# A change to a kernel

A Trainium2 kernel in raw Bass. Each change is traced through the code before it is run; then its result is given, and at the end why.

## The inputs

From the reference program:

~~~python
D_MODEL = 1024
BATCH = 1
SEQ = 1024
DEPTH = 2
DEC_BATCH = 8
DEC_SEQ = 1
PAST_LEN = 1024
PAGE_SIZE = 128
HEAD_DIM = 64
N_A_HEADS = 8
A_WIDTH = N_A_HEADS * HEAD_DIM
N_Q_HEADS = 8
N_KV_HEADS = 2
GQA_GROUP = N_Q_HEADS // N_KV_HEADS
B_WIDTH = N_Q_HEADS * HEAD_DIM
KV_WIDTH = N_KV_HEADS * HEAD_DIM
MIX_WIDTH = A_WIDTH + B_WIDTH
DECAY_LORA = 64
AAA_LORA = 64
GATE_LORA = 160
A_PROJ = 3 * A_WIDTH + DECAY_LORA + AAA_LORA + GATE_LORA
B_PROJ = B_WIDTH + 2 * KV_WIDTH
IN_PROJ = A_PROJ + B_PROJ
WINDOW = 128
BLOCK = WINDOW
WIN_BUF = min(WINDOW, PAST_LEN)
D_FF = -(-8 * D_MODEL // (3 * 256)) * 256
ROPE_THETA = 10000.0
NORM_EPS = 1e-5
LNX_EPS = 64e-5
ATTN_SCALE = HEAD_DIM ** -0.5
kernel_name = "hybrid_rwkv7_swa_sink_decoder_step"
F32 = jnp.float32
~~~

The reference program's inputs, by name, type and shape:

~~~text
x_prompt: float32 [1, 1024, 1024]
x_sample: float32 [8, 1, 1024]
state_rwkv: float32 [2, 8, 8, 64, 64]
state_shift: float32 [2, 8, 1824]
cache_k_win: float32 [2, 8, 128, 2, 64]
cache_v_win: float32 [2, 8, 128, 2, 64]
attn_norm: float32 [2, 1024]
w_in: float32 [2, 1024, 2592]
mu: float32 [2, 1824]
w0: float32 [2, 512]
w_decay_up: float32 [2, 64, 512]
a0: float32 [2, 512]
w_a_up: float32 [2, 64, 512]
w_g_up: float32 [2, 160, 512]
k_k: float32 [2, 512]
k_a: float32 [2, 512]
r_k: float32 [2, 8, 64]
lnx_g: float32 [2, 512]
lnx_b: float32 [2, 512]
sinks: float32 [2, 8]
w_out: float32 [2, 1024, 1024]
ffn_norm: float32 [2, 1024]
w_gate: float32 [2, 1024, 2816]
w_up: float32 [2, 1024, 2816]
w_down: float32 [2, 2816, 1024]
final_norm: float32 [1024]
~~~

## The kernel

This version passes the check below. Parts that the changes do not touch are left out, as marked.

~~~python
from contextlib import ExitStack
import numpy as np
import concourse.bass as bass
from concourse import mybir
F32 = mybir.dt.float32
F32R = mybir.dt.float32r
ALU = mybir.AluOpType
ACT = mybir.ActivationFunctionType
AX = mybir.AxisListType
L = 2
DM = 1024
KT = DM // 128
# ... lines 13 to 37 left out
ENGINES = ("tensor", "vector", "scalar", "pool")
# ... lines 39 to 56 left out
        self.at, self.per_round = {}, {}
class Count:
# ... lines 59 to 74 left out
    def step(self, name=None, ahead=0):
        self.load(self.own, name, ahead)
        return 1
    def also(self, name):
        self.steps.at[self.l, name] = self.total(self.own)
    def mine(self):
        return self.total(self.own)
    def at(self, name, back=0):
        return self.steps.known[0][self.l - back, name] if self.steps.known else 1
# ... lines 84 to 88 left out
    def step(self, name=None):
        self.n += 1
        self.steps.at[self.own, self.n] = None
        self.steps.per_round[self.own] = max(self.n, self.steps.per_round.get(self.own, 0))
        if name is not None:
            self.steps.at[self.own, name] = self.n
        return 1
# ... lines 96 to 98 left out
    at, per_round = steps.known
# ... lines 100 to 120 left out
EX = PJ + NIN * T
TOTAL = (END - BASE) // 4
RING = TOTAL - 9 * U
FIXED = RING - NCST - 160
def program(nc, d, steps):
    with ExitStack() as ctx:
        fence = ctx.enter_context(nc.sbuf_tensor("fence", [128, (nc.sbuf_bytes_remaining - 64) // 4], F32))
        del fence
        at = lambda name, n, off, dt=F32: nc.alloc_sbuf_tensor_at(name, [128, n], dt, offset=BASE + 4 * off)
# ... lines 130 to 139 left out
        bank = [ctx.enter_context(nc.psum_tensor(f"bank{i}", [128, 512], F32)) for i in range(8)]
# ... lines 141 to 181 left out
        QT = PJ + 15 * T
# ... lines 183 to 196 left out
        Tt = at("c_Tt", 4096, QT)[:, :].rearrange("p (f k n t) -> p f k n t", f=2, k=4, n=8)
# ... lines 198 to 200 left out
        NX = at("c_NX", 4096, EX)[:, :].rearrange("p (f b s) -> p f b s", f=2, b=32)
# ... lines 202 to 219 left out
        elim = [at(f"c_N{f}", 1024, RING + 4608 + 2304 * f) for f in range(2)]
        inv = [at(f"c_T{f}", 1024, RING + 5632 + 2304 * f) for f in range(2)]
        prod = [at(f"c_NT{f}", 256, RING + 6656 + 2304 * f) for f in range(2)]
        lo, hi = slice(0, 64), slice(64, 128)
        HEAD = (lo, hi)
# ... lines 225 to 234 left out
        ta, tb = ([at(f"d_t{n}_{q}", 512, off + 512 * n)[:, :].rearrange("p (b i) -> p b i", b=8) for n in range(3)]
# ... lines 236 to 247 left out
        TOKENS = (slice(0, 128), slice(128, 256), slice(CW - 128, CW))
        BY_TOKEN = slice(CW, CW + 3)
        out_order = lambda k, c: 2 * k + c if c < 2 else 2 * KT + TURN.index(k)
        out_at = lambda i: divmod(i, 2) if i < 2 * KT else (TURN[i - 2 * KT], 2)
        sem = lambda n: ctx.enter_context(nc.semaphore(n))
        tensor_steps, vector_steps, scalar_steps, pool_steps = (sem(n + "_steps") for n in ENGINES)
# ... lines 254 to 276 left out
        cs = lambda c: slice(c * CW, (c + 1) * CW)
        tk = lambda n: slice(n * CH, (n + 1) * CH)
# ... lines 279 to 281 left out
        def _(eng):
            e = Count(steps, "const_in")
            def fill_dma(l, k, wait=True):
                g, s, _ = unit_of(l, k)
# ... lines 286 to 302 left out
            for l in e.layers(L):
# ... lines 304 to 315 left out
                for k in range(6, NIN):
                    if k == 9:
                        eng.wait_ge(vector_steps, e.at("rq_add42"))
                        for h in range(2):
                            eng.dma_start(ks[HEAD[1 - h], :], proj[HEAD[h], 19, :]).then_inc(keys_in, e.load("keys_in", "keys_in" if h else None))
# ... lines 321 to 333 left out
                for k in range(4):
                    eng.wait_ge(scalar_steps, e.at(f"att_high{k}"))
                    eng.dma_start(kept_tile("att_high_keep", k), att_tmp[:, :].bitcast(F32)).then_inc(att_high_out, e.load("att_high_out", f"att_high_out{k}"))
                    eng.wait_ge(pool_steps, e.at(f"att_low{k}"))
# ... lines 338 to 364 left out
                eng.wait_ge(pool_steps, e.at("out_low13"))
                eng.dma_start(x[:, 4:8, 0:2 * CW], kept[:, 4:8, 0:2 * CW]).then_inc(x_back[4], e.load("x_back4", "x_back4"))
                for k in range(NIN + 3, UL + 3 if l < L - 1 else UL):
# ... lines 368 to 370 left out
                    if k == NIN + 9:
                        eng.wait_ge(pool_steps, e.at("out_low23"))
# ... lines 373 to 397 left out
        def _(eng):
            e = Count(steps, "pool")
            eng.sem_inc(pool_steps, CREDIT)
            def fill_low(l, k):
                g, s, _ = unit_of(l, k)
# ... lines 403 to 406 left out
            for l in e.layers(L):
                def att_low(k):
                    eng.wait_ge(scalar_steps, e.at(f"att_high{k}"))
                    v = proj[:, 15 + k, :]
                    eng.tensor_tensor(v.bitcast(F32R), v, att_tmp[:, :].bitcast(F32), ALU.subtract).then_inc(pool_steps, e.step(f"att_low{k}"))
                def k_squared(o):
# ... lines 413 to 417 left out
                    eng.tensor_tensor(ksq[o % 2][:, :], proj[:, 4 + o, :], proj[:, 4 + o, :], ALU.mult).then_inc(pool_steps, e.step(f"ksq{o}"))
# ... lines 419 to 433 left out
                eng.memset(lw[:, :, :, 0], 0.0).then_inc(pool_steps, e.step("lw_zero"))
                eng.dma_start(hh[:, 4:8, :], d["att_high_keep"].rearrange("p (k t) -> p k t", k=4)).then_inc(att_high_back, e.load("att_high_back", "att_high_back"))
                eng.wait_ge(vector_steps, e.at("b0"))
                eng.wait_ge(tensor_steps, e.at("kk_spread0"))
                for f in range(2):
                    eng.memset(inv[f][:, :], 0.0).then_inc(pool_steps, e.step())
                eng.wait_ge(pool_steps, e.mine())
                for f in range(2):
                    eng.memset(inv[f][:, 0:1024:33], 1.0).then_inc(pool_steps, e.step(f"unit{f}"))
                eng.wait_ge(shift_out, e.at("shift_out"))
                eng.wait_ge(scalar_steps, e.at("exp_down0"))
# ... lines 445 to 454 stand in the diff
                    eng.tensor_tensor(hl[:, o, cs(c)], proj[:, 4 + o, cs(c)], hh[:, o, cs(c)].bitcast(F32), ALU.subtract).then_inc(pool_steps, e.step(f"out_low{c}{o}"))
                kept_low = d["att_keep"].rearrange("p (k t) -> p k t", k=4)
                for c in range(NC3):
                    eng.wait_ge(tensor_steps, e.at(f"bkt{11 + 2 * c}"))
                    eng.dma_start(hl[:, 4:8, cs(c)], kept_low[:, :, cs(c)]).then_inc(att_back[c], e.load(f"att_back{c}", f"att_back{c}"))
                    if c == 0:
                        for o in range(4):
                            out_low(c, o)
                eng.sem_inc(pool_idle, 1)
# ... lines 464 to 475 left out
            for c in range(NC3):
                for k in range(1, KT):
                    eng.wait_ge(scalar_steps, e.at(f"nf_sq{c}{k}"))
                    if k > 1:
                        eng.wait_ge(pool_steps, e.mine())
                    eng.tensor_tensor(acc[:, c, :], acc[:, c, :] if k > 1 else sq[:, 0, :], sq[:, k, :], ALU.add).then_inc(pool_steps, e.step(f"nf_sum{c}{k}"))
        @block.scalar
        def _(eng):
# ... lines 484 to 486 left out
            def fill_high(l, k, used=None, back=0):
                _, s, loaded = unit_of(l, k)
# ... lines 489 to 491 left out
                eng.copy(wh[s][:, :], raw[s][:, :]).then_inc(w_high, 1)
# ... lines 493 to 504 left out
            for l in e.layers(L):
                def high(c):
                    if l:
                        eng.wait_ge(tensor_steps, e.at(f"ff{NR - 1}_u1{c}", back=1))
                    elif c:
# ... lines 510 to 551 left out
                def att_probs(i):
# ... lines 553 to 556 left out
                    eng.copy(pT[i % 2][:, 2:4, w0:2, :], bank[3][:, :].rearrange("p (j w t) -> p j w t", j=2, w=2)[:, :, w0:2, :]
                             ).then_inc(scalar_steps, e.step(f"a_ptc_high{i}"))
                def att_put(i):
                    n, g = divmod(i, 2)
                    eng.wait_ge(tensor_steps, e.at(f"a_pv{i}"))
                    eng.copy(proj[:, 15 + 2 * g:17 + 2 * g, n * WIN:n * WIN + WIN], bank[4][:, 0:256].rearrange("p (k t) -> p k t", k=2)
                             ).then_inc(scalar_steps, e.step(f"a_put{i}"))
                def att_slot(s):
# ... lines 565 to 571 left out
                    if s == DEC_QZ:
                        eng.wait_ge(tensor_steps, e.at("d_qz"))
                        eng.copy(qz[:, :], bank[1][:, 0:64]).then_inc(scalar_steps, e.step("d_qz_c"))
                        eng.wait_ge(window_in, e.at("window_in"))
                        eng.copy(Kw[:, :, 127], proj[:, 19, NP_:T]).then_inc(scalar_steps, e.step("k_new"))
                        eng.copy(Vw[:, :, 127], proj[:, 20, NP_:T]).then_inc(scalar_steps, e.step("v_new"))
                    if s == DEC_VT:
# ... lines 579 to 582 left out
                        for q in range(2):
                            eng.wait_ge(tensor_steps, e.at(f"d_vt{q}"))
                            eng.copy(VwT[:, 4 * q:4 * q + 4, :], bank[4 + q][:, :].rearrange("p (b t) -> p b t", b=4)).then_inc(scalar_steps, e.step(f"d_vtc{q}"))
                    if s == DEC_PT:
                        eng.wait_ge(tensor_steps, e.at("d_pt"))
                        eng.copy(pTd[:, :], bank[0][:, 0:64]).then_inc(scalar_steps, e.step("d_ptc"))
                    if s == DEC_PV:
                        eng.wait_ge(tensor_steps, e.at("d_pv"))
                        eng.copy(ov[:, :], bank[1][:, 0:64]).then_inc(scalar_steps, e.step("d_ov"))
                    if s == DEC_PLACE:
                        eng.wait_ge(tensor_steps, e.at("d_place"))
                        eng.copy(proj[:, 15:19, NP_:T], bank[0][:, 0:32].rearrange("p (k t) -> p k t", k=4)).then_inc(scalar_steps, e.step("att_dec"))
                    if s in HIGH_AT:
                        k = HIGH_AT[s]
                        if k:
                            eng.wait_ge(att_high_out, e.at(f"att_high_out{k - 1}"))
                            eng.wait_ge(pool_steps, e.at(f"att_low{k - 1}"))
                        else:
                            eng.wait_ge(scalar_steps, e.at("att_dec"))
                        eng.copy(att_tmp[:, :], proj[:, 15 + k, :]).then_inc(scalar_steps, e.step(f"att_high{k}"))
# ... lines 603 to 611 left out
                for u in range(NIN):
                    k = ORDER[u]
                    for c in range(NC3):
                        if (u, c) == (6, 1):
                            for q in range(2):
                                eng.wait_ge(tensor_steps, e.at(f"a_vt{q}"))
                                eng.copy(vT[:, 4 * q:4 * q + 4, :], bank[4 + q][:, :].rearrange("p (n d) -> p n d", n=4)).then_inc(scalar_steps, e.step(f"a_vtc{q}"))
                        if u >= ATT_UNIT:
                            att_slot(slot_of(u, c))
                    if k < 15:
                        eng.wait_ge(vector_steps, e.at(f"win_ev{u}{NC3 - 1}"))
                        eng.copy(raw9[:, k, :], proj[:, k, NP_ - 1:T]).then_inc(scalar_steps, e.step("raw9_last" if u == NIN - 1 else f"raw9_{k}"))
                    if u + 3 < NIN:
                        fill_high(l, u + 3, used=f"win_mm{u}2")
                eng.wait_ge(pool_steps, e.at("lw_zero"))
# ... lines 627 to 629 left out
                def lora(i):
# ... lines 631 to 644 left out
                    eng.wait_ge(scalar_steps, e.mine())
# ... lines 646 to 648 left out
                lora(2)
                lora(3)
                for o in PAIRS:
                    eng.wait_ge(vector_steps, e.at(f"log_sum{o}"))
                    a(e2_flat[:, o, :], lw_flat[:, o, :], ACT.Exp, scale=CDEC).then_inc(scalar_steps, e.step(f"exp_up{o}"))
                    eng.wait_ge(scalar_steps, e.mine())
                    a(lw_flat[:, o, :], lw_flat[:, o, :], ACT.Exp, scale=-CDEC).then_inc(scalar_steps, e.step(f"exp_down{o}"))
                a(wdec, lwd, ACT.Exp, scale=-CDEC).then_inc(scalar_steps, e.step("wdec"))
                eng.wait_ge(vector_steps, e.at("b_dec"))
                for f in range(2):
# ... lines 659 to 665 stand in the diff
                for i in range(4 * NC3):
                    eng.wait_ge(tensor_steps, e.at(f"gate{i}"))
                    eng.copy(proj[:, 4 + i % 4, cs(i // 4)], bank[3 + i % 5][:, 0:CW]).then_inc(scalar_steps, e.step(f"gate_ev{i}"))
                def values(n):
                    eng.wait_ge(tensor_steps, e.at(f"vt{n // 2}"))
                    if n > 1:
                        eng.wait_ge(tensor_steps, e.at(f"y{n - 2}"))
                    if n % 2:
                        eng.wait_ge(vector_steps, e.at(f"y_bv{n // 2}"))
                    rows = k_rows[n % 2]
                    eng.copy(AV[n % 2][rows], bank[3][rows, :].rearrange("p (k e t) -> p e k t", k=4, e=2)).then_inc(scalar_steps, e.step(f"v_ev{n}"))
                def keys(n):
# ... lines 678 to 680 left out
                    eng.copy(BKT, bank[2][:, :].rearrange("p (k t) -> p k t", k=4)).then_inc(scalar_steps, e.step(f"bk_ev{n}"))
                def corner(n, h, w):
                    rows, f = slice(64 * h, 64 * h + 32), n // 8
                    if w == 0:
                        eng.wait_ge(tensor_steps, e.at(f"z{n}_{h}"))
                        eng.copy(Zs[rows, n % 2, :], bank[7][rows, 256:384]).then_inc(scalar_steps, e.step(f"z_ev{n}_{h}"))
                    else:
                        eng.wait_ge(tensor_steps, e.at(f"t21_{n}_{h}"))
                        eng.copy(Tt[rows, f, :, n % 8, 32:64], bank[7][rows, 384:512].rearrange("p (k t) -> p k t", k=4)
                                 ).then_inc(scalar_steps, e.step(f"t21_ev{n}_{h}"))
# ... lines 691 to 698 left out
                def out_high(c, o):
                    eng.copy(hh[:, o, cs(c)], proj[:, 4 + o, cs(c)]).then_inc(scalar_steps, e.step(f"out_high{c}{o}"))
                a(yss[:, 0:1], eps_lnx, ACT.Sqrt).then_inc(scalar_steps, e.step("root_table"))
                eng.wait_ge(pool_steps, e.at("S_zero"))
# ... lines 703 to 709 left out
                for n in range(NCH):
                    bh = b_rows[n % 2]
                    for h in range(2):
                        eng.wait_ge(tensor_steps, e.at(f"s1_{n}"))
                        eng.copy(SA0[HEAD[h]], bank[4 + h][HEAD[h], 0:256].rearrange("p (k t) -> p k t", k=4)).then_inc(scalar_steps, e.step(f"sa0_{n}_{h}"))
# ... lines 715 to 720 left out
                    for h in range(2):
                        eng.wait_ge(tensor_steps, e.at(f"s2_{n}"))
                        eng.copy(AV[n % 2][bh, h], bank[6 + h][bh, 0:256].rearrange("p (k t) -> p k t", k=4)).then_inc(scalar_steps, e.step(f"sa_{n}_{h}"))
# ... lines 724 to 738 left out
                    of_head = yt[n // 2 % 5][HEAD[n % 2], :].rearrange("p (k h i) -> p h k i", k=4, h=2)
                    for h in range(2):
                        eng.copy(of_head[:, h], bank[1 if h else 5 - n % 2][HEAD[n % 2], 0:256].rearrange("p (k i) -> p k i", k=4)
# ... lines 742 to 754 left out
                def square(k, c):
# ... lines 756 to 759 left out
                    elif p > 1:
# ... lines 761 to 780 left out
                def mid_high(i, j, c):
# ... lines 782 to 784 left out
                    eng.copy(mh[:, j, cs(c)], midf[:, c, :]).then_inc(scalar_steps, e.step(f"ff{i}_high{j}{c}"))
# ... lines 786 to 828 left out
            for c in range(NC3):
                for k in range(KT):
                    eng.wait_ge(vector_steps, e.at(f"ff{NR - 1}_add{c}{k}", back=1))
                    if c:
                        eng.wait_ge(pool_steps, e.at(f"nf_sum{c - 1}{max(k, 1)}"))
# ... lines 834 to 838 left out
        def _(eng):
# ... lines 840 to 859 left out
            for l in e.layers(L):
# ... lines 861 to 863 left out
                if l == 0:
                    for c in range(NC3):
                        for k in range(KT):
                            if c == 0 and k % 2 == 0:
                                eng.wait_ge(x_first[k // 2], e.at(f"x_first{k // 2}"))
                            elif c and k == 0:
                                eng.wait_ge(x_in[c], e.at(f"x_in{c}"))
                            low(0, c, k)
                def sums(c):
                    for k in range(1, KT):
                        eng.wait_ge(scalar_steps, e.at(f"n1_sq{c}{k}"))
                        if k > 1:
                            eng.wait_ge(vector_steps, e.mine())
# ... lines 877 to 894 left out
                def edges(first, last, name):
                    w = slice(first, last)
                    mu = par[:, PAR["mu"] + first:PAR["mu"] + last]
                    eng.wait_ge(vector_steps, e.mine())
# ... lines 899 to 901 left out
                    eng.wait_ge(vector_steps, e.mine())
                    tt(proj[:, w, 0], proj[:, w, 0], dif[:, w], ALU.subtract).then_inc(vector_steps, e.step())
                    tt(edge[:, w], edge[:, w], bcast(mu, 2, 8), ALU.mult).then_inc(vector_steps, e.step())
                    eng.wait_ge(vector_steps, e.mine())
                    tt(proj[:, w, NP_:T], raw9[:, w, 1:9], edge[:, w], ALU.add).then_inc(vector_steps, e.step(name))
                def rope(p, c):
# ... lines 908 to 911 left out
                    if i:
                        eng.wait_ge(vector_steps, e.mine())
# ... lines 914 to 919 left out
                def att_denominator(i):
# ... lines 921 to 923 left out
                    eng.wait_ge(vector_steps, e.mine())
                    eng.reciprocal(st(i, 5), st(i, 3)).then_inc(vector_steps, e.step(f"a_recip{i}"))
                    eng.wait_ge(vector_steps, e.mine())
                    v = sm[i % 4][:, 0, k0:256]
                    ts(v, v, st(i, 5, 1), None, ALU.mult).then_inc(vector_steps, e.step(f"a_scaled_low{i}"))
                def att_scores(i):
# ... lines 930 to 938 left out
                    eng.wait_ge(vector_steps, e.mine())
                    eng.tensor_reduce(st(i, 0), sm[i % 4][:, :, k0:256], AX.X, ALU.max).then_inc(vector_steps, e.step())
                    eng.wait_ge(vector_steps, e.mine())
                    tt(st(i, 0), st(i, 0), sink_of(i), ALU.max).then_inc(vector_steps, e.step())
                    eng.wait_ge(vector_steps, e.mine())
# ... lines 944 to 954 left out
                def dec_scores():
                    eng.wait_ge(vector_steps, e.mine())
# ... lines 957 to 959 left out
                    eng.wait_ge(vector_steps, e.mine())
                    eng.tensor_reduce(dm, smd[0:8], AX.X, ALU.max).then_inc(vector_steps, e.step())
                    eng.wait_ge(vector_steps, e.mine())
                    ts(dm, dm, par[0:8, PAR["sinkcol"]:PAR["sinkcol"] + 1], None, ALU.max).then_inc(vector_steps, e.step())
                    eng.wait_ge(vector_steps, e.mine())
                    tt(smd[0:8], smd[0:8], bcol(dm), ALU.subtract).then_inc(vector_steps, e.step("d_sub"))
                def dec_probs():
# ... lines 967 to 969 left out
                    eng.wait_ge(vector_steps, e.mine())
                    tt(dd, dd, stat[0:8, 8:16], ALU.add).then_inc(vector_steps, e.step())
                    eng.wait_ge(vector_steps, e.mine())
                    eng.reciprocal(dr, dd).then_inc(vector_steps, e.step())
                    eng.wait_ge(vector_steps, e.mine())
# ... lines 975 to 977 left out
                def heads_kk():
                    eng.wait_ge(tensor_steps, e.at("d_place"))
                    tt(hk, heads, bcast(kkv, 2, 8), ALU.mult).then_inc(vector_steps, e.step())
                    eng.wait_ge(vector_steps, e.mine())
                    tt(hk, hk, bcast(kkv, 2, 8), ALU.mult).then_inc(vector_steps, e.step("heads_kk"))
                    tt(hr, heads, bcast(par[:, PAR["r_k"]:PAR["r_k"] + 4], 2, 8), ALU.mult).then_inc(vector_steps, e.step("heads_r_k"))
                def kk_recip(c):
                    eng.wait_ge(scalar_steps, e.at(f"knorm{c}"))
                    ts(nrm[0:8, cs(c)], nrm[0:8, cs(c)], 1e-12, None, ALU.max).then_inc(vector_steps, e.step())
                    eng.wait_ge(vector_steps, e.mine())
# ... lines 988 to 1032 left out
                def log_sum(o):
                    eng.wait_ge(scalar_steps, e.at(f"lw{o}1"))
                    eng.wait_ge(pool_steps, e.at("lw_zero"))
# ... lines 1036 to 1051 left out
                eng.wait_ge(vector_steps, e.at("b0"))
                for o in PAIRS:
                    scaled(o)
                eng.tensor_copy(bdec, bb[:, :, NP_:T]).then_inc(vector_steps, e.step("b_dec"))
                eng.tensor_copy(kdec, proj[:, 4:8, NP_:T]).then_inc(vector_steps, e.step("k_dec"))
                eng.tensor_copy(rdec, proj[:, 0:4, NP_:T]).then_inc(vector_steps, e.step("r_dec"))
                eng.wait_ge(vector_steps, e.mine())
                for o in range(4):
                    tt(k_up(o), chunks(proj[:, 4 + o, :]), steps65(e2[:, o, :, 1:65]), ALU.mult).then_inc(vector_steps, e.step(f"k_up{o}"))
                    eng.wait_ge(vector_steps, e.mine())
# ... lines 1062 to 1102 stand in the diff
                        if n > 1:
                            eng.wait_ge(tensor_steps, e.at(f"y{n - 2}"))
                        tt(GM[n % 2][:, h], bank[h][:, :].rearrange("p (k t) -> p k t", k=4), bcast(c_("gram"), 1, 4), ALU.mult
                           ).then_inc(vector_steps, e.step(f"gram{n}" if h else None))
                def y_centre(m):
                    v = heads_of(yt[m % 5][:, :])
                    eng.wait_ge(scalar_steps, e.at(f"y_ev{2 * m + 1}"))
                    if m:
                        eng.wait_ge(vector_steps, e.at(f"y_centred{m - 1}"))
                    eng.tensor_reduce(ymu[:, :], v, AX.X, ALU.add).then_inc(vector_steps, e.step(f"y_mu{m}"))
                    eng.wait_ge(vector_steps, e.at(f"y_mu{m}"))
                    stt(v, bcast(ymu[:, :], 2, HD), -1.0 / HD, v, ALU.mult, ALU.add).then_inc(vector_steps, e.step(f"y_centred{m}"))
                def y_variance(m):
                    eng.wait_ge(scalar_steps, e.at(f"y_sq{m}"))
                    if m:
                        eng.wait_ge(vector_steps, e.at(f"y_n{m - 1}"))
                    eng.tensor_reduce(yss[:, :], heads_of(ysq[:, :]), AX.X, ALU.add).then_inc(vector_steps, e.step(f"y_ss{m}"))
                def y_norm(m):
                    z = yn[m % 2]
                    eng.wait_ge(scalar_steps, e.at(f"y_rt{m}"))
# ... lines 1123 to 1129 stand in the diff
                    tt(heads_of(z[:, :]), heads_of(yt[m % 5][:, :]), bcast(yss[:, :], 2, HD), ALU.mult).then_inc(vector_steps, e.step(f"y_scaled{m}"))
                    eng.wait_ge(vector_steps, e.at(f"y_scaled{m}"))
                    tt(z[:, :], z[:, :], lgr[:, :], ALU.mult).then_inc(vector_steps, e.step(f"y_gain{m}"))
                    eng.wait_ge(vector_steps, e.at(f"y_gain{m}"))
                    tt(z[:, :], z[:, :], bv[m % 5][:, :], ALU.add).then_inc(vector_steps, e.step(f"y_n{m}"))
                def y_gate(m):
                    for o in range(4):
                        v = proj[:, 4 + o, 128 * m:128 * m + 128]
                        eng.wait_ge(tensor_steps, e.at(f"yt{m}"))
                        stt(v, bank[2][:, 128 * o:128 * o + 128], pc("lb", o), v, ALU.add, ALU.mult).then_inc(vector_steps, e.step(f"y_gated{m}" if o == 3 else None))
                def bonus_v(m):
                    eng.wait_ge(scalar_steps, e.at(f"v_ev{2 * m}"))
                    if m == 0:
                        eng.wait_ge(scalar_steps, e.at("ctok_ev"))
                        eng.wait_ge(scalar_steps, e.at(f"gate_ev{4 * NC3 - 1}"))
# ... lines 1145 to 1178 stand in the diff
                        y_variance(SQUARE_AT[n])
                    if n in CENTRE_AT:
                        y_centre(CENTRE_AT[n])
                    eng.wait_ge(tensor_steps, e.at(f"s3_{n}"))
                    if n:
                        eng.wait_ge(tensor_steps, e.at(f"y{n - 1}"))
                        eng.wait_ge(vector_steps, e.at(f"S_new{n - 1}"))
                    else:
                        eng.wait_ge(pool_steps, e.at("S_zero"))
# ... lines 1188 to 1195 stand in the diff
                        y_gate(NORM_AT[n])
                col = lambda v: bcast(v, 2, 64)
                banked = lambda b: bank[b][:, :].rearrange("p (b i) -> p b i", b=8)
                iib = bcast(II, 1, 8)
                def dec_in(i, j):
                    p = 2 * i + j
                    if i:
                        eng.wait_ge(vector_steps, e.at(f"dec_y0{j}"))
                    tt(t1[j], SD[:, p], col(nkk[:, p, NP_:T]), ALU.mult).then_inc(vector_steps, e.step(f"dp_sa_in{i}{j}"))
                    tt(t2[j], iib, col(proj[:, 8 + p, NP_:T]), ALU.mult).then_inc(vector_steps, e.step(f"dp_v_in{i}{j}"))
# ... lines 1206 to 1229 left out
                def dec_bonus():
                    tt(dbp[:, :], rdec[:, :, :].rearrange("p k t -> p (k t)"), kdec[:, :, :].rearrange("p k t -> p (k t)"), ALU.mult).then_inc(vector_steps, e.step())
                    eng.wait_ge(vector_steps, e.mine())
                    tt(by4(dbp), by4(dbp), bcast(par[:, PAR["r_k"]:PAR["r_k"] + 4], 2, 8), ALU.mult).then_inc(vector_steps, e.step("dn_r_k_k"))
                def dec_squares():
                    eng.wait_ge(tensor_steps, e.at("dn_bonus"))
                    eng.tensor_copy(dyc[:, :], bank[2][:, 0:32]).then_inc(vector_steps, e.step())
                    eng.wait_ge(vector_steps, e.mine())
# ... lines 1238 to 1240 left out
                    eng.wait_ge(vector_steps, e.mine())
                    tt(by4(dbo), by4(dbo), bcast(par[:, PAR["lb"]:PAR["lb"] + 4], 2, 8), ALU.add).then_inc(vector_steps, e.step("dn_bias"))
                def dec_out():
                    eng.wait_ge(scalar_steps, e.at("dn_root"))
                    eng.reciprocal(drs[:, :], drs[:, :]).then_inc(vector_steps, e.step())
                    eng.wait_ge(vector_steps, e.mine())
                    tt(dyc[:, :], dyc[:, :], drs[:, :], ALU.mult).then_inc(vector_steps, e.step())
                    eng.wait_ge(vector_steps, e.mine())
                    tt(dyc[:, :], dyc[:, :], dbo[:, :], ALU.add).then_inc(vector_steps, e.step())
                    eng.wait_ge(vector_steps, e.mine())
# ... lines 1251 to 1266 left out
                def gate_root(i, j, c):
# ... lines 1268 to 1270 left out
                    elif j:
# ... lines 1272 to 1278 left out
                def mid(i, j, c):
# ... lines 1280 to 1283 left out
                    elif i:
# ... lines 1285 to 1402 left out
        def _(eng):
# ... lines 1404 to 1417 left out
            def unit(l, k):
                g, s, _ = unit_of(l, k)
# ... lines 1420 to 1425 left out
            def tile(s, out, c, ready=None):
                for k in range(KT):
                    if ready:
                        eng.wait_ge(vector_steps, e.at(f"{ready}_low{c}{k}"))
                    last = column(out, s, slice(k * 128, k * 128 + 128), hh[:, k, cs(c)], hl[:, k, cs(c)], k == 0, k == KT - 1)
                return last
            for l in e.layers(L):
# ... lines 1433 to 1448 left out
                def att_scores(i):
# ... lines 1450 to 1456 left out
                    for p in range(2):
                        for h in range(2):
                            keys = slice((n - 1) * WIN + k0, (n + 1) * WIN)
                            last = mm(bank[h][:, 256 * p + k0:256 * p + 256], proj[HEAD[h], 15 + 2 * g + p, n * WIN:(n + 1) * WIN],
                                      proj[HEAD[h], 19, keys] if g == h else ks[HEAD[h], keys], start=True, stop=True)
# ... lines 1462 to 1474 left out
                def att_values(i):
# ... lines 1476 to 1482 left out
                    first = 0 if n else 1
                    for p in range(2):
                        for w in range(first, 2):
                            for h in range(2):
                                last = mm(bank[4][HEAD[h], 128 * p:128 * p + 128], vT[:, n - 1 + w, 64 * g:64 * g + 64], pT[i % 2][:, 2 * p + h, w, :],
                                          start=w == first, stop=w == 1)
# ... lines 1489 to 1528 left out
                def kk_sum(o):
                    eng.wait_ge(pool_steps, e.at(f"ksq{o}"))
# ... lines 1531 to 1539 left out
                for u in range(NIN):
                    w = unit(l, u)
                    for c in range(NC3):
# ... lines 1543 to 1545 left out
                        elif s == 1:
                            eng.wait_ge(vector_steps, e.at("rq_add12"))
                        elif u > 1:
                            eng.wait_ge(vector_steps, e.at(f"win_ev{u - 2}{c}"))
                        elif u and l:
# ... lines 1551 to 1585 left out
                def lora(i):
                    o = PAIRS[i]
                    oc = slice(128 * o, 128 * o + 128)
                    for q in range(2):
                        if i:
                            eng.wait_ge(scalar_steps, e.at(f"a{PAIRS[i - 1]}{q}"))
                        for w in range(2):
                            last = mm(bank[3 * w + q][:, :], wda[HEAD[w], oc], proj[HEAD[w], 12, 512 * q:512 * q + 512], start=True, stop=True)
# ... lines 1594 to 1617 left out
                def system(f):
                    for o in range(4) if f else PAIRS:
# ... lines 1620 to 1624 left out
                        elif o < 3:
                            eng.wait_ge(scalar_steps, e.at(f"X_ev0{o}1"))
                        else:
                            eng.wait_ge(scalar_steps, e.at("X_ev031"))
                        for n in range(8 * f, 8 * f + 8):
                            for h in range(2):
                                last = mm(bank[4 * h + o][HEAD[h], 64 * (n % 8):64 * (n % 8) + 64], a_dn(o)[HEAD[h], tk(n)], b_of(o, n)[HEAD[h]],
# ... lines 1632 to 1635 left out
                def grams(n):
# ... lines 1637 to 1640 left out
                    for o in range(4):
                        for h in range(2):
                            last = mm(bank[h][:, 128 * o:128 * o + 128], bk_of(o, n)[HEAD[h]], ar_of(HEAD[h], o, n),
# ... lines 1644 to 1661 left out
                def from_values(n):
# ... lines 1663 to 1668 left out
                    for o in range(4):
                        for h in range(2):
                            last = mm(bank[4 + h][HEAD[h], 64 * o:64 * o + 64], GM[n % 2][kh, h, o, 0:64], AV[n % 2][kh, h, o, :],
                               start=(o == 0), stop=False, skip_group_check=True)
                    last.then_inc(tensor_steps, e.step(f"s0_{n}"))
                def corner(n, h, w):
                    f, b = n // 8, n % 8
                    left, right = slice(64 * h, 64 * h + 32), slice(64 * h + 32, 64 * h + 64)
                    if w == 0:
                        eng.wait_ge(vector_steps, e.at(f"T_out{f}1"))
                        if n:
                            eng.wait_ge(scalar_steps, e.at(f"t21_ev{n - 1}_{h}"))
                        if n == 0 or n == 8:
                            for o in range(4):
                                eng.wait_ge(scalar_steps, e.at(f"X_ev{f}{o}1"))
                        for o in range(4):
                            last = mm(bank[7][left, 256 + 32 * o:288 + 32 * o], NX[right, f, 8 * o + b, 0:32], Tt[right, f, o, b, 32:64], start=True, stop=True)
                        last.then_inc(tensor_steps, e.step(f"z{n}_{h}"))
                    else:
                        eng.wait_ge(vector_steps, e.at(f"T11_out{f}"))
                        eng.wait_ge(scalar_steps, e.at(f"z_ev{n}_{h}"))
# ... lines 1690 to 1692 left out
                        last.then_inc(tensor_steps, e.step(f"t21_{n}_{h}"))
# ... lines 1694 to 1702 left out
                for o in range(4):
                    eng.wait_ge(scalar_steps, e.at(f"X_ev1{o}1"))
                for i in range(4 * NC3):
                    oc = slice(128 * (i % 4), 128 * (i % 4) + 128)
# ... lines 1707 to 1715 left out
                    for o in range(4):
                        last = mm(bank[2][:, 128 * o:128 * o + 128], yn[m % 2][:, 128 * o:128 * o + 128], ident, is_transpose=True, start=True, stop=True)
                    last.then_inc(tensor_steps, e.step(f"yt{m}"))
                eng.wait_ge(scalar_steps, e.at("ctok_ev"))
                grams(0)
                keys(0)
                values(0)
                corner(0, 0, 0)
                corner(0, 1, 0)
# ... lines 1725 to 1731 stand in the diff
                for n in range(NCH):
                    q, more, bh = n % 2, n + 1 < NCH, b_rows[n % 2]
                    if n:
                        eng.wait_ge(vector_steps, e.at(f"S_new{n - 1}"))
                    eng.wait_ge(tensor_steps, e.at(f"s0_{n}"))
                    for o in range(4):
                        for h in range(2):
                            last = mm(bank[4 + h][HEAD[h], 64 * o:64 * o + 64], a_dn(o)[HEAD[h], tk(n)], St[q][HEAD[h], o, :],
                                      start=False, stop=True, skip_group_check=True)
                    last.then_inc(tensor_steps, e.step(f"s1_{n}"))
                    if more:
                        grams(n + 1)
# ... lines 1744 to 1750 stand in the diff
                            last = mm(bank[6 + h][bh, 64 * o:64 * o + 64], Tt[HEAD[h], n // 8, o, n % 8, :], SA0[HEAD[h], o, :], start=True, stop=True)
                    last.then_inc(tensor_steps, e.step(f"s2_{n}"))
                    if more:
                        keys(n + 1)
                        if n % 2:
                            values(n + 1)
                    eng.wait_ge(scalar_steps, e.at(f"bk_ev{n}"))
                    for h in range(2):
                        eng.wait_ge(scalar_steps, e.at(f"sa_{n}_{h}"))
                    for o in range(4):
                        for h in range(2):
                            last = mm(bank[6][HEAD[h], 256 + 64 * o:320 + 64 * o], BKT[:, o, HEAD[h]], AV[q][:, h, o, :], start=True, stop=True)
# ... lines 1763 to 1767 left out
                    y_of = lambda h, o: bank[1 if h else 5 - q][HEAD[q], 64 * o:64 * o + 64]
                    if more:
                        eng.wait_ge(vector_steps, e.at(f"gram{n + 1}"))
                    for o in range(4):
                        for h in range(2):
                            mm(y_of(h, o), r_dn(o)[HEAD[h], tk(n)], St[q][HEAD[h], o, :], start=(o == 0), stop=False, skip_group_check=True)
# ... lines 1774 to 1798 left out
                def out_column(k, c):
# ... lines 1800 to 1804 left out
                    if k == (TURN[0] if c == 2 else 0):
                        eng.wait_ge(scalar_steps, e.at(f"out_high{c}3"))
                        eng.wait_ge(pool_steps, e.at(f"out_low{c}3"))
# ... lines 1808 to 1850 left out
                def gate_up(i, j, w, c):
# ... lines 1852 to 1854 left out
                    elif w == 0 and i:
                        eng.wait_ge(vector_steps, e.at(f"ff{i - 1}_root1{c}"))
                    elif j:
                        eng.wait_ge(vector_steps, e.at(f"ff{i}_mid0{c}"))
                    elif i:
                        eng.wait_ge(vector_steps, e.at(f"ff{i - 1}_mid1{c}"))
                    tile(s, bank[3 * w + c][:, 0:CW], c, "n2" if (i, j, w) == (0, 0, 0) else None).then_inc(tensor_steps, e.step(f"ff{i}_{'gu'[w]}{j}{c}"))
                for i in range(NR):
# ... lines 1863 to 1884 left out
                    for c in range(NC3):
                        eng.wait_ge(vector_steps, e.at(f"ff{i}_low1{c}"))
                        for k in range(KT):
# ... lines 1888 to 1891 left out
                            elif i:
# ... lines 1893 to 1895 left out
                            for j in range(2):
                                last = column(bank[banks[n % len(banks)]][:, 0:CW], s[j], slice(128 * k, 128 * k + 128),
                                              mh[:, j, cs(c)], ml[:, j, cs(c)], j == 0, j == 1)
                            last.then_inc(tensor_steps, e.step(f"ff{i}_d{c}{k}"))
                            if i == NR - 1 and l == L - 1 and c:
                                e.l += 1
                                if k == 4:
                                    eng.wait_ge(pool_steps, e.at(f"nf_sum{c - 1}{KT - 1}"))
# ... lines 1904 to 1911 left out
            eng.wait_ge(pool_steps, e.at(f"nf_sum{NC3 - 1}{KT - 1}"))
# ... lines 1913 to 1915 left out
def _consts():
    C = np.zeros((128, NCST), np.float32)
    put = lambda n, v: C.__setitem__((slice(None), slice(CST[n][0], CST[n][0] + CST[n][1])), v)
# ... lines 1919 to 1934 left out
    inv = (10000.0 ** (-np.arange(32) / 32)).astype(np.float32)
    pos = np.concatenate([np.arange(NP_), np.full(NS, 1024)]).astype(np.float32)
    ang = (pos[None, :] * inv[r % 32][:, None]).astype(np.float32)
# ... lines 1938 to 1945 left out
    S = np.zeros((2, 2, 128, 128), np.float32)
# ... lines 1947 to 2016 left out
def kernel(**inputs):
# ... lines 2018 to 2021 left out
    for _ in range(2):
# ... lines 2023 to 2038 left out
~~~

## The check

Each version is built for the chip and then run in the instruction-level simulator with its race detector on. The run must end, and the outputs must be finite and agree with the reference within bounds. A version can fail by a data race, a semaphore race, a deadlock, NaN or inf, wrong values, a read of memory that it has not written, or a refusal by the build. The simulator fills memory that was never written with NaN and refuses most reads of bytes that still belong to an earlier tile.

## Change 1, to the kernel above

~~~diff
--- before.py
+++ after.py
@@ -445,10 +445,11 @@
                 eng.tensor_copy(pend, lw[:, :, :, 64]).then_inc(pool_steps, e.step("p_end"))
                 eng.wait_ge(vector_steps, e.at("r_down3"))
                 eng.memset(St[0], 0.0).then_inc(pool_steps, e.step("S_zero"))
-                for h in range(2):
-                    eng.wait_ge(pool_steps, e.mine())
-                    eng.memset(Tt[64 * h + 32:64 * h + 64, :, :, :, 0:32], 0.0).then_inc(pool_steps, e.step("T12_zero" if h else None))
-                eng.wait_ge(pool_steps, e.mine())
+                for f in range(2):
+                    for h in range(2):
+                        eng.wait_ge(vector_steps, e.at(f"T_out{f}0"))
+                        eng.wait_ge(pool_steps, e.mine())
+                        eng.memset(Tt[64 * h + 32:64 * h + 64, f, :, :, 0:32], 0.0).then_inc(pool_steps, e.step(f"T12_zero{f}{h}"))
                 def out_low(c, o):
                     eng.wait_ge(scalar_steps, e.at(f"out_high{c}{o}"))
                     eng.wait_ge(tensor_steps, e.at(f"bkt{11 + 2 * c}"))
@@ -659,7 +660,10 @@
                     for o in range(4) if f else PAIRS:
                         eng.wait_ge(tensor_steps, e.at(f"X{f}{o}"))
                         for h in range(2):
-                            eng.copy(NX[HEAD[h], f, 8 * o:8 * o + 8, :], bank[4 * h + o][HEAD[h], :].rearrange("p (n s) -> p n s", n=8)
+                            upper, lower = slice(64 * h, 64 * h + 32), slice(64 * h + 32, 64 * h + 64)
+                            eng.copy(NX[upper, f, 8 * o:8 * o + 8, 32:64], bank[4 * h + o][upper, :].rearrange("p (n s) -> p n s", n=8)[:, :, 0:32]
+                                     ).then_inc(scalar_steps, e.step())
+                            eng.copy(NX[lower, f, 8 * o:8 * o + 8, :], bank[4 * h + o][lower, :].rearrange("p (n s) -> p n s", n=8)
                                      ).then_inc(scalar_steps, e.step(f"X_ev{f}{o}{h}"))
                 eng.wait_ge(tensor_steps, e.at("ctok"))
                 eng.copy(ctok, bank[0][:, 0:64].rearrange("p (m g) -> p m g", m=8)).then_inc(scalar_steps, e.step("ctok_ev"))
@@ -1062,41 +1066,32 @@
                     tt(proj[:, 4 + o, :], proj[:, o, :], proj[:, 4 + o, :], ALU.mult).then_inc(vector_steps, e.step(f"rk{o}"))
                     eng.wait_ge(vector_steps, e.mine())
                     tt(chunks(r_dn(o)), chunks(proj[:, o, :]), steps65(lw[:, o, :, 1:65]), ALU.mult).then_inc(vector_steps, e.step(f"r_down{o}"))
-                block_rows = lambda h, w: slice(64 * h + 32 * w, 64 * h + 32 * w + 32)
-                every = slice(0, 128)
-                def blocks_in(f, r, w, name):
-                    eng.transpose(elim[f][r, :].rearrange("p (s t) -> p s t", s=32),
-                                  NX[r, f, :, 32 * w:32 * w + 32].rearrange("p b s -> p s b")).then_inc(vector_steps, e.step(name))
-                def blocks_in_low(f):
-                    blocks_in(f, every, 1, f"N_low{f}")
-                def blocks_in_high(f, h):
-                    eng.wait_ge(vector_steps, e.at(f"N_low{f}"))
-                    blocks_in(f, block_rows(h, 0), 0, f"N_high{f}{h}")
+                def blocks_in(f):
+                    for o in range(4):
+                        eng.wait_ge(scalar_steps, e.at(f"X_ev{f}{o}1"))
+                    eng.transpose(elim[f][:, :].rearrange("p (s t) -> p s t", s=32),
+                                  NX[:, f, :, 32:64].rearrange("p b s -> p s b")).then_inc(vector_steps, e.step(f"N_in{f}"))
                 def eliminate(f, first, last):
                     N, W = elim[f], inv[f][:, :].rearrange("p (t s) -> p t s", t=32)
                     for j in range(first, last):
                         left, done = 31 - j, j + 1
                         pr = prod[f][:, 0:left * done].rearrange("p (t s) -> p t s", t=left)
-                        eng.wait_ge(vector_steps, e.mine() if j > first else e.at(f"N_high{f}1") if j == 0 else e.at(f"gone{f}_{j - 1}"))
+                        eng.wait_ge(vector_steps, e.mine() if j > first else e.at(f"N_in{f}") if j == 0 else e.at(f"gone{f}_{j - 1}"))
                         tt(pr, bcast(N[:, 32 * j + j + 1:32 * j + 32], 2, done), bcast(W[:, j, 0:done], 1, left), ALU.mult).then_inc(vector_steps, e.step())
                         eng.wait_ge(vector_steps, e.mine())
                         tt(W[:, j + 1:32, 0:done], W[:, j + 1:32, 0:done], pr, ALU.add).then_inc(vector_steps, e.step(f"gone{f}_{j}"))
-                def blocks_out(f, r, w, name):
-                    eng.transpose(Tt[r, f, :, :, 32 * w:32 * w + 32].rearrange("p k n t -> p t (k n)"),
-                                  inv[f][r, :].rearrange("p (t s) -> p t s", t=32)).then_inc(vector_steps, e.step(name))
+                def blocks_out(f, w):
+                    eng.transpose(Tt[:, f, :, :, 32 * w:32 * w + 32].rearrange("p k n t -> p t (k n)"),
+                                  inv[f][:, :].rearrange("p (t s) -> p t s", t=32)).then_inc(vector_steps, e.step(f"T_out{f}{w}"))
                 def corner_out(f):
                     eng.transpose(T11[:, f].rearrange("p b s -> p s b"),
                                   inv[f][:, :].rearrange("p (t s) -> p s t", t=32)).then_inc(vector_steps, e.step(f"T11_out{f}"))
-                for o in range(4):
-                    eng.wait_ge(scalar_steps, e.at(f"X_ev0{o}1"))
-                blocks_in_low(0)
-                for h in range(2):
-                    blocks_in_high(0, h)
+                blocks_in(0)
                 eng.wait_ge(pool_steps, e.at("unit1"))
                 eliminate(0, 0, 31)
                 eng.wait_ge(vector_steps, e.mine())
                 eng.wait_ge(pool_steps, e.at("p_end"))
-                blocks_out(0, every, 1, "T_out01")
+                blocks_out(0, 1)
                 def grams(n):
                     for h in range(2):
                         eng.wait_ge(tensor_steps, e.at(f"g{n}"))
@@ -1123,7 +1118,7 @@
                     eng.reciprocal(yss[:, :], yss[:, :]).then_inc(vector_steps, e.step(f"y_rs{m}"))
                     if m == 0:
                         eng.wait_ge(lg_in, e.at("lg_in"))
-                        eng.wait_ge(vector_steps, e.at("T_out110"))
+                        eng.wait_ge(vector_steps, e.at("T_out10"))
                     if m > 1:
                         eng.wait_ge(tensor_steps, e.at(f"yt{m - 2}"))
                     eng.wait_ge(vector_steps, e.at(f"y_rs{m}"))
@@ -1145,34 +1140,27 @@
                     if m > 4:
                         eng.wait_ge(vector_steps, e.at(f"y_n{m - 5}"))
                     tt(heads_of(bv[m % 5][:, :]), heads_of(bank[3][:, :]), bcast(ctok[:, m, :], 2, HD), ALU.mult).then_inc(vector_steps, e.step(f"y_bv{m}"))
-                FIRST = (0, 0, 5, 9, 12, 15, 19, 23, 27, 31)
+                FIRST = (0, 4, 8, 11, 14, 17, 20, 23, 27, 31)
                 grams(0)
+                blocks_out(0, 0)
                 corner_out(0)
                 bonus_v(0)
-                for h in range(2):
-                    blocks_out(0, block_rows(h, 0), 0, f"T_out0{h}0")
                 for n in range(NCH):
                     if n == 0:
-                        for o in range(4):
-                            eng.wait_ge(scalar_steps, e.at(f"X_ev1{o}1"))
-                        blocks_in_low(1)
-                    elif n == 1:
-                        blocks_in_high(1, 1)
+                        blocks_in(1)
                     elif n < 6:
                         eliminate(1, FIRST[2 * n - 2], FIRST[2 * n - 1])
                     elif n == 6:
                         corner_out(1)
-                    elif n == 7:
-                        blocks_out(1, block_rows(0, 0), 0, "T_out100")
                     if n + 1 < NCH:
                         grams(n + 1)
                     if 0 < n < 5:
                         eliminate(1, FIRST[2 * n - 1], FIRST[2 * n])
                     elif n == 5:
                         eng.wait_ge(vector_steps, e.at("gone1_30"))
-                        blocks_out(1, every, 1, "T_out11")
-                    elif n == 7:
-                        blocks_out(1, block_rows(1, 0), 0, "T_out110")
+                        blocks_out(1, 1)
+                    elif n == 6:
+                        blocks_out(1, 0)
                     if n in NORM_AT:
                         y_norm(NORM_AT[n])
                     if n in SQUARE_AT:
@@ -1188,8 +1176,6 @@
                     tt(St[1 - n % 2], bank[6][:, 256:512].rearrange("p (k t) -> p k t", k=4), St[n % 2], ALU.add).then_inc(vector_steps, e.step(f"S_add{n}"))
                     eng.wait_ge(vector_steps, e.at(f"S_add{n}"))
                     tt(St[1 - n % 2], St[1 - n % 2], bcast(pend[:, :, n], 2, 64), ALU.mult).then_inc(vector_steps, e.step(f"S_new{n}"))
-                    if n == 0:
-                        blocks_in_high(1, 0)
                     if n % 2 and n + 1 < NCH:
                         bonus_v((n + 1) // 2)
                     if n in NORM_AT:
@@ -1725,7 +1711,6 @@
                 from_values(0)
                 corner(0, 0, 1)
                 corner(0, 1, 1)
-                eng.wait_ge(pool_steps, e.at("T12_zero"))
                 eng.wait_ge(pool_steps, e.at("S_zero"))
                 corner(1, 0, 0)
                 corner(1, 1, 0)
@@ -1744,7 +1729,7 @@
                     for h in range(2):
                         eng.wait_ge(scalar_steps, e.at(f"sa0_{n}_{h}"))
                         if n % 8 == 0:
-                            eng.wait_ge(vector_steps, e.at(f"T_out{n // 8}{h}0"))
+                            eng.wait_ge(pool_steps, e.at(f"T12_zero{n // 8}{h}"))
                         eng.wait_ge(scalar_steps, e.at(f"t21_ev{n}_{h}"))
                     for o in range(4):
                         for h in range(2):
~~~

### Trace

1. The hunks in order.
 - Pool: `T12_zero` was two memsets of `Tt[64h+32:64h+64, :, :, :, 0:32]`. It becomes four, per `f` and `h`, each after `vector_steps` at `T_out{f}0`. The trailing `eng.wait_ge(pool_steps, e.mine())` goes.
 - Scalar: the X evacuation into `NX` from banks `4h+o` is split in two. Upper rows get columns 32:64 only, lower rows get all 64.
 - Vector: `blocks_in` becomes one 128-partition transpose per `f` from `NX[:, f, :, 32:64]`. `blocks_out(f, w)` covers all 128 partitions.
 - Vector `y_norm`: `T_out110` becomes `T_out10`.
 - Vector main loop: new `FIRST`, new placement, and the `n == 0` `blocks_in_high(1, 0)` is removed.
 - Tensor: the `T12_zero` wait is removed before `corner(1, 0, 0)`.
 - Tensor: the wait before s2 becomes `T12_zero{n//8}{h}` on `pool_steps`.

2. What is the math layout? Each head and chunk has a 64x64 triangular system. `system(f)` writes `bank[4h+o][HEAD[h], 64*(n%8)...]` with 64 columns, and `NX[p, f, b, s]` has p = 64h + row and b = 8o+n%8. Before, the low transpose took `NX[every, f, :, 32:64]` and the high ones took rows `block_rows(h,0)`, columns 0:32. So the elim input for the upper rows (0:32 of each head) came from columns 0:32, and for the lower rows from columns 32:64: the two diagonal blocks.
 In the new code one transpose reads columns 32:64 for all rows. For upper rows the new evacuation puts PSUM columns 0:32 into `NX` columns 32:64, which is the diagonal block. For lower rows columns 32:64 hold columns 32:64 as before. The elim input is the same.

3. Who else reads `NX` in the upper rows? `corner` w=0 reads `NX[right, f, 8*o+b, 0:32]` with right = rows 64h+32..64h+64, the lower rows, all columns evacuated. Upper columns 0:32 are unwritten now, and the only transpose reads 32:64. No read of unwritten bytes appears in the printed lines.

4. The split copy: source `bank[4h+o][upper,:]` rearranged to `p n s`, then `[:, :, 0:32]`; destination is 32 partitions, 8 x 32. Start partitions are 0/32/64/96, and output and input share partitions. Legal for ScalarE, fp32. The first has an unnamed `e.step()`, the second is `X_ev{f}{o}{h}`. A waiter on `X_ev` needs a count that includes the earlier step; the semaphore counts completions on one FIFO engine, so reaching the second's value implies the first was counted. `bank` reuse after `X_ev` is covered the same way.

5. `blocks_in` out: `elim[f]` is 1024 wide, viewed s=32 by t=32, against an input of `p s b` = 32 x 32. Each 32x32 block transposes within its partition quadrant, as before with `every`. For f=0 it waits `X_ev0{o}1` for all four o; those follow h=0 copies if the step order is per o then h. Fine. It was previously named `N_low`/`N_high`; `eliminate` now waits `N_in{f}` at j==0.

6. Output layout. Before, `blocks_out(f, every, 1)` wrote `Tt[:, f, :, :, 32:64]` for all rows, then rows `block_rows(h,0)` columns 0:32 got the upper block inverse. Rows lower, columns 0:32 had to be zero (T12_zero). The upper rows' columns 32:64 get t21 from the scalar copy `t21_ev`, overwriting the transpose output.
 Now `blocks_out(f, 0)` writes all rows at columns 0:32, so the lower rows receive the lower inverse there, and Pool zeroes them afterwards. Zero after write: the Pool wait is on `T_out{f}0`. The s2 matmul reads `Tt[HEAD[h], n//8, o, n%8, :]` after `T12_zero{f}{h}`. Final contents agree.

7. Ordering of `Tt` aliasing. `Tt` sits at `QT` = PJ+15T, that is `proj` rows 15 and up. Old memsets ran early, after `r_down3`. The new transpose `T_out00` comes after `grams(0)`; `blocks_out(0,1)` had already written Tt after `p_end`. The release of proj 15.. was covered for that write; columns 0:32 share the same region, so the same release applies. For f=1, the corresponding first write is `T_out11`, later still.

8. Corner reads: w=0 reads `Tt[right, f, o, b, 32:64]` after `T_out{f}1`. Columns 32:64 are untouched by Pool. Corner(n,h,1) waits `T11_out{f}` and `z_ev`. The scalar `t21_ev` write to `Tt[upper, ..., 32:64]` follows corner 1, which follows z, which waited `T_out{f}1`. Ordered.

9. Does s2 have order with the upper-row `T_out{f}0` write, on the Tensor queue? `T12_zero{f}{h}` follows a Pool wait on `T_out{f}0`, so it is transitive: Vector's transpose, Pool's wait, Pool's memset, Tensor's wait. For (f=0, h=0), only h=0 rows are zeroed, but the transpose itself is complete for all rows. Tensor waits both h. Closed.

10. Pool deadlock? Pool now waits in program order for `T_out00`, then `T_out10`, before going on to `out_low`, `att_back` and the later work. `T_out10` is issued by Vector at n==6 after `grams(7)`. Does anything needed before Vector's n=6 depend on Pool work after these memsets? `out_low(c, o)` waits `bkt{11+2c}`, a Tensor step of trip 10 or later, so later Pool work is well after chunk 6 anyway. `S_zero` is before the memsets. `pool_idle` follows the `c` loop, which needs bkt15. No consumer before chunk 6 comes from there.
 Does Vector reach n=0's `T_out00` without needing `T12_zero`? `grams(0)` waits `g0` from Tensor, and Tensor `grams(0)` is behind the waits for `X_ev1{o}1` and `ctok_ev` in print. `p_end` is before. Tensor's `corner(1, 0, 0)` waits `T_out01` and `t21_ev0`; `t21` needs `T11_out0`, given by `corner_out(0)` after `blocks_out(0,0)`. No cycle.

11. Chunk 8: s2_8 waits `T12_zero1{h}`, which needs `T_out10` at Vector n=6. `corner(8,..)` waits `T_out11` (n=5) and `T11_out1` (n=6). These are issued earlier than chunk 8. Lookahead of corners: `corner(1,0,0)` is queued before the loop, so in the loop `corner(n+2, h, 0)` is plausible, at n=6 for chunk 8. `T_out11` is at n=5, `T11_out1` at n=6 before `grams(7)`: no later than in the old code.

12. The `eliminate` ranges. New `FIRST=(0,4,8,11,14,17,20,23,27,31)`. n=1: (0,4) then (4,8); n=2: (8,11),(11,14); n=3: (14,17),(17,20); n=4: (20,23),(23,27); n=5: (27,31) via `FIRST[8],FIRST[9]`. All 31 steps, then `gone1_30` wait and `blocks_out(1,1)`. n=6: `corner_out(1)`, grams(7), `blocks_out(1,0)`. `inv[1]` was settled by the `gone1_30` wait. Names `gone1_{j-1}` exist at each first j.

13. `blocks_in(1)` at n=0 waits `X_ev1{o}1`, before `grams(1)`; the old code waited for the same steps there. Does `elim[1]` collide with memory still in use? The old `blocks_in_low(1)` wrote all 128 rows of `elim[1]` at the same point. Closed.

14. Ring use: `elim`, `inv`, `prod` sit in the ring at RING+4608... `y_norm` m=0 waits `lg_in` and the last reader of `inv`: before, `T_out110`; now `T_out10` at n=6, the last read of `inv[1]`. What waits release that region for loads or yn tiles? DMA waits in omitted lines might name removed names (`T_out110`, `T12_zero`). A name left behind would show as a missing key; the diff updates two, and omitted lines cannot be among edited ones. All printed remaining references are consistent. `NORM_AT` first entry must be later than n=6 in code order; with m=0 the old required n=7 done. `T_out10` is now earlier, so no deadlock.

15. `T_out` naming: `blocks_out(f,w)` names `T_out{f}{w}`: `T_out01`, `T_out00`, `T_out11`, `T_out10`. Corner's `T_out{f}1` matches, Pool's `T_out{f}0` matches.

16. Vector transposes over 128 partitions read `inv` with write `Tt[...,0:32]`, `p t (k n)`: for fixed f, strides k 512 and n 64, mergeable as 8*64=512. Same as w=1. Legal.

17. Does `blocks_out(0,0)` on Vector race with scalar `t21_ev` writes or Tensor reads? Column ranges 0:32 and 32:64 differ. Tensor reads of `Tt` f=0 at s2_0 follow `T12_zero0`. Layer wrap: for l=1, `Tt` bytes are `proj` tiles rewritten by the next layer; Pool's memset of f=1 precedes s2_8, which precedes everything later. Ordered.

18. Removed trailing Pool wait: `e.mine()` after the memset ordered Pool's later instructions. Next Pool op is `out_low`, touching `hl` and `proj[:,4+o]`, not `Tt` or `St`. Its `bkt11` wait comes after s2_8, which waited for every T12 memset. The first memset's `e.mine()` still waits for `S_zero`. `T12_zero11` is observed through Tensor. Closed.

19. The Pool memset's shape: `Tt[64h+32:64h+64, f, :, :, 0:32]` is a 3-free-dim pattern of 4x8x32 on 32 partitions from 32 or 96, smaller than the passing form. SBUF, legal.

20. Weighing: no fault found. The riskiest new access is the Pool memset over bytes just written by `blocks_out(f, 0)`; it is closed by `eng.wait_ge(vector_steps, e.at(f"T_out{f}0"))` and, for the reader, by `eng.wait_ge(pool_steps, e.at(f"T12_zero{n // 8}{h}"))`. The residual risk lies in left-out lines that release the NX, ring or Tt regions. The forecast is a pass.

Verdict before the run: it passes the check (chance of passing: 82 in 100).

### Result

The version passed the check. It also gave the right result on a Trainium2 chip.

## Why change 1 passed

A near version failed with a data race:

~~~text
RaceCondition: Serialization hazard (Pool instruction with Q7 core 2 writing SBUF partitions 32-47 then Pool instruction with Q7 core 0 writing SBUF partitions 32-47): the earlier instruction is Pool instruction #42 and engine Pool is only synchronized with Pool instructions through #41 when the current instruction issues; two Q7 cores both reading, or both writing, the same 16 SBUF partitions at the same time can corrupt data and hang the Pool engine (seen on trn2 hardware). Make the Pool engine wait for the earlier instruction's completion before it issues the current one.
Earlier instruction:
[cut]
~~~

From that version to this one:

~~~diff
--- before.py
+++ after.py
@@ -449,4 +449,5 @@
                     for h in range(2):
                         eng.wait_ge(vector_steps, e.at(f"T_out{f}0"))
+                        eng.wait_ge(pool_steps, e.mine())
                         eng.memset(Tt[64 * h + 32:64 * h + 64, f, :, :, 0:32], 0.0).then_inc(pool_steps, e.step(f"T12_zero{f}{h}"))
                 def out_low(c, o):
~~~

The easiest place to break is the first Pool memset of `T12_zero`, just behind `eng.memset(St[0], 0.0)`. `St[0]` is used on both `HEAD` halves, so it spans 128 partitions and core 2 takes 32-47. The next memset starts at partition 32. Counted from that start, its core 0 takes 32-47. The destinations differ, but the two cores share 16 partitions.

The Trainium skill's GPSIMD page says consecutive Pool instructions are no barrier between Q7 cores. The message supplies the deciding rule: two cores writing the same partitions need the earlier instruction's completion.

The near version lacked only `eng.wait_ge(pool_steps, e.mine())` there. Its `T_out00` wait did not help. Before that transpose Vector had waited for `p_end`, whose copy directly precedes the `St[0]` memset, and Vector waits for `S_zero` only later, in the loop. That fits "only synchronized with Pool instructions through #41" and makes #42 likely the `S_zero` memset; the message does not name the pair.

With `e.mine()`, `S_zero` completes first. The following memsets alternate starts 32 and 96, so each partition group meets the same core again. `out_low` comes later, behind `bkt11`, which the Tensor order puts after `s2_8` and its `T12_zero1` waits; the `keys` body is left out.

The trace in hindsight. The forecast was right, but the deciding risk was not reasoned out. Step 18 records that "The first memset's e.mine() still waits for S_zero" without testing why Pool needs it, and weighs the dropped trailing wait first by bytes touched. Step 20 ranks the wrong line: it closes the memset with the `T_out{f}0` wait, which the near version also had.

Step 14 is false in "must be later than n=6": `blocks_out(1, 0)` precedes `y_norm` within trip 6, so trip 6 suffices; likewise the old "required n=7 done" needed only the earlier part of trip 7. Step 18's "Next Pool op is `out_low`" passes over the `att_back0` DMA, which Pool issues first, behind the same `bkt11` wait.

Steps 11 and 14 rested on left-out lookahead and ring lines, and step 18 on the unprinted `keys` body. The result settles those doubts for the checker. The layout argument in steps 2 to 6 and the step ranges in 12 recount correctly.

To carry over. A wait on another engine counts only if that engine's signal follows, directly or through a chain of waits, the earlier Pool instruction's completion.
